# Instruction order held manual across the whole gMLP and sliding-window step, with the rotary scratch reworked to match

A Trainium2 kernel in Tile, reviewed for correctness before it was run.

## The reference

~~~python
import jax, jax.numpy as jnp
from jax import lax
import numpy as np
D_MODEL = 2048
BATCH = 1
SEQ = 256
DEPTH = 1
DEC_BATCH = 1
DEC_SEQ = 64
PAST_LEN = 256
CHUNK = 64
GMLP_CHUNK = 128
GMLP_WIDTH = D_MODEL
GMLP_GROUPS = 8
GMLP_GROUP_DIM = GMLP_WIDTH // GMLP_GROUPS
N_HEADS = 32
N_KV_HEADS = 4
HEAD_DIM = 64
Q_REP = N_HEADS // N_KV_HEADS
WINDOW = 128
WIN_CHUNKS = WINDOW // CHUNK
ROPE_THETA = 500000.0
ROT_DIM = HEAD_DIM // 4
D_FF = ((8 * D_MODEL // 3 + 255) // 256) * 256
Q_WIDTH = N_HEADS * HEAD_DIM
KV_WIDTH = N_KV_HEADS * HEAD_DIM
IN_COLS = 2 * GMLP_WIDTH + Q_WIDTH + 2 * KV_WIDTH
EPS = 1e-6
NEG = -1e30
kernel_name = "hybrid_gmlp_swa_streaming_step"
def _rmsnorm(x, g):
    xf = x.astype(jnp.float32)
    y = xf * lax.rsqrt(jnp.mean(xf * xf, axis=-1, keepdims=True) + EPS)
    return (y * g.astype(jnp.float32)).astype(x.dtype)
def _layernorm(x, g, b):
    xf = x.astype(jnp.float32)
    mu = jnp.mean(xf, axis=-1, keepdims=True)
    var = jnp.mean(jnp.square(xf - mu), axis=-1, keepdims=True)
    y = (xf - mu) * lax.rsqrt(var + EPS)
    return (y * g.astype(jnp.float32) + b.astype(jnp.float32)).astype(x.dtype)
def _partial_rope(x, pos):
    half = ROT_DIM // 2
    inv_freq = jnp.float32(ROPE_THETA) ** (-(jnp.arange(half, dtype=jnp.float32) * 2.0 / ROT_DIM))
    ang = pos[:, None] * inv_freq[None, :]
    cos = jnp.cos(ang)[:, None, :]
    sin = jnp.sin(ang)[:, None, :]
    xr = x[..., :ROT_DIM].astype(jnp.float32)
    x1, x2 = xr[..., :half], xr[..., half:]
    rot = jnp.concatenate([x1 * cos - x2 * sin, x2 * cos + x1 * sin], axis=-1)
    return jnp.concatenate([rot.astype(x.dtype), x[..., ROT_DIM:]], axis=-1)
def _project(x, norm_g, w_in):
    B, S, _ = x.shape
    xn = _rmsnorm(x, norm_g)
    h = xn @ w_in
    z = jax.nn.gelu(h[..., :2 * GMLP_WIDTH])
    u, v = z[..., :GMLP_WIDTH], z[..., GMLP_WIDTH:]
    o = 2 * GMLP_WIDTH
    q = h[..., o:o + Q_WIDTH].reshape(B, S, N_HEADS, HEAD_DIM)
    k = h[..., o + Q_WIDTH:o + Q_WIDTH + KV_WIDTH].reshape(B, S, N_KV_HEADS, HEAD_DIM)
    va = h[..., o + Q_WIDTH + KV_WIDTH:].reshape(B, S, N_KV_HEADS, HEAD_DIM)
    return xn, u, v, q, k, va
def _gmlp_mix(u, vn, ws, bs):
    B, N, L, _ = vn.shape
    i = jnp.arange(GMLP_CHUNK)
    mask = (i[None, :] // CHUNK) <= (i[:, None] // CHUNK)
    wm = (ws * mask.astype(ws.dtype))[:, :L, :L]
    vg = vn.reshape(B, N, L, GMLP_GROUPS, GMLP_GROUP_DIM)
    s = jnp.einsum('gij,bnjgc->bnigc', wm, vg) + bs[:, :L].T[None, None, :, :, None]
    return u * s.reshape(B, N, L, GMLP_WIDTH)
def _sink_softmax(s, sink):
    sk = sink.astype(jnp.float32)[:, :, None]
    m = jnp.maximum(jnp.max(s, axis=-1), sk)
    p = jnp.exp(s - m[..., None])
    den = jnp.sum(p, axis=-1) + jnp.exp(sk - m)
    return p / den[..., None]
def _swa_prompt(q, k, v, sinks):
    B, S, _, _ = q.shape
    nC = S // CHUNK
    padw = ((0, 0), (WINDOW, 0), (0, 0), (0, 0))
    kp = jnp.pad(k, padw).reshape(B, nC + WIN_CHUNKS, CHUNK, N_KV_HEADS, HEAD_DIM)
    vp = jnp.pad(v, padw).reshape(B, nC + WIN_CHUNKS, CHUNK, N_KV_HEADS, HEAD_DIM)
    kb = jnp.concatenate([kp[:, i:i + nC] for i in range(WIN_CHUNKS + 1)], axis=2)
    vb = jnp.concatenate([vp[:, i:i + nC] for i in range(WIN_CHUNKS + 1)], axis=2)
    key_chunk = jnp.arange(nC)[:, None] + jnp.repeat(jnp.arange(WIN_CHUNKS + 1), CHUNK)[None, :] - WIN_CHUNKS
    valid = key_chunk >= 0
    qg = q.reshape(B, nC, CHUNK, N_KV_HEADS, Q_REP, HEAD_DIM)
    s = jnp.einsum('bnqhrd,bnkhd->bnhrqk', qg, kb).astype(jnp.float32) * (HEAD_DIM ** -0.5)
    s = jnp.where(valid[None, :, None, None, None, :], s, NEG)
    p = _sink_softmax(s, sinks.reshape(N_KV_HEADS, Q_REP)).astype(v.dtype)
    o = jnp.einsum('bnhrqk,bnkhd->bnqhrd', p, vb)
    return o.reshape(B, S, Q_WIDTH)
def _swa_sample(q, k_all, v_all, sinks):
    B, T, _, _ = q.shape
    qg = q.reshape(B, T, N_KV_HEADS, Q_REP, HEAD_DIM)
    s = jnp.einsum('bqhrd,bkhd->bhrqk', qg, k_all).astype(jnp.float32) * (HEAD_DIM ** -0.5)
    p = _sink_softmax(s, sinks.reshape(N_KV_HEADS, Q_REP)).astype(v_all.dtype)
    o = jnp.einsum('bhrqk,bkhd->bqhrd', p, v_all)
    return o.reshape(B, T, Q_WIDTH)
def _merge_and_ffn(x, xn, a, o, w_gate, b_gate, w_branch_a, w_branch_b, w_out,
                   norm_ffn_g, w_ffn_gate, w_ffn_up, w_ffn_down):
    g = jax.nn.sigmoid(xn @ w_gate + b_gate)
    g_a, g_b = g[..., :D_MODEL], g[..., D_MODEL:]
    x = x + (g_a * (a @ w_branch_a) + g_b * (o @ w_branch_b)) @ w_out
    h = _rmsnorm(x, norm_ffn_g)
    return x + (jax.nn.silu(h @ w_ffn_gate) * (h @ w_ffn_up)) @ w_ffn_down
def setup_inputs(seed: int = 0) -> dict:
    key = jax.random.key(seed)
    ks = jax.random.split(key, 24)
    f32 = jnp.float32
    swa_len = min(WINDOW, PAST_LEN)
    def nrm(k, shape, scale):
        return jax.random.normal(k, shape, f32) * scale
    return {
        "x_prompt": nrm(ks[0], (BATCH, SEQ, D_MODEL), 1.0),
        "x_sample": nrm(ks[1], (DEC_BATCH, DEC_SEQ, D_MODEL), 1.0),
        "cache_swa_k": nrm(ks[2], (DEPTH, DEC_BATCH, swa_len, N_KV_HEADS, HEAD_DIM), 1.0),
        "cache_swa_v": nrm(ks[3], (DEPTH, DEC_BATCH, swa_len, N_KV_HEADS, HEAD_DIM), 1.0),
        "norm_mix_g": 1.0 + nrm(ks[4], (DEPTH, D_MODEL), 0.02),
        "w_in": nrm(ks[5], (DEPTH, D_MODEL, IN_COLS), D_MODEL ** -0.5),
        "gmlp_ln_g": 1.0 + nrm(ks[6], (DEPTH, GMLP_WIDTH), 0.02),
        "gmlp_ln_b": nrm(ks[7], (DEPTH, GMLP_WIDTH), 0.02),
        "gmlp_ws": nrm(ks[8], (DEPTH, GMLP_GROUPS, GMLP_CHUNK, GMLP_CHUNK), GMLP_CHUNK ** -0.5),
        "gmlp_bs": 1.0 + nrm(ks[9], (DEPTH, GMLP_GROUPS, GMLP_CHUNK), 0.1),
        "attn_sinks": nrm(ks[10], (DEPTH, N_HEADS), 0.5),
        "w_gate": nrm(ks[11], (DEPTH, D_MODEL, 2 * D_MODEL), D_MODEL ** -0.5),
        "b_gate": nrm(ks[12], (DEPTH, 2 * D_MODEL), 0.02),
        "w_branch_a": nrm(ks[13], (DEPTH, GMLP_WIDTH, D_MODEL), GMLP_WIDTH ** -0.5),
        "w_branch_b": nrm(ks[14], (DEPTH, Q_WIDTH, D_MODEL), Q_WIDTH ** -0.5),
        "w_out": nrm(ks[15], (DEPTH, D_MODEL, D_MODEL), D_MODEL ** -0.5),
        "norm_ffn_g": 1.0 + nrm(ks[16], (DEPTH, D_MODEL), 0.02),
        "w_ffn_gate": nrm(ks[17], (DEPTH, D_MODEL, D_FF), D_MODEL ** -0.5),
        "w_ffn_up": nrm(ks[18], (DEPTH, D_MODEL, D_FF), D_MODEL ** -0.5),
        "w_ffn_down": nrm(ks[19], (DEPTH, D_FF, D_MODEL), D_FF ** -0.5),
        "final_norm_g": 1.0 + nrm(ks[20], (D_MODEL,), 0.02),
    }
def reference(x_prompt, x_sample, cache_swa_k, cache_swa_v, norm_mix_g, w_in, gmlp_ln_g, gmlp_ln_b,
              gmlp_ws, gmlp_bs, attn_sinks, w_gate, b_gate, w_branch_a, w_branch_b, w_out,
              norm_ffn_g, w_ffn_gate, w_ffn_up, w_ffn_down, final_norm_g):
    Bp, S, _ = x_prompt.shape
    Bs, T, _ = x_sample.shape
    pos_p = jnp.arange(S, dtype=jnp.float32)
    pos_s = PAST_LEN + jnp.arange(T, dtype=jnp.float32)
    keep_p = min(WINDOW, S)
    xp, xs = x_prompt, x_sample
    kp_list, vp_list, ks_list, vs_list, gv_list = [], [], [], [], []
    for l in range(DEPTH):
        xn, u, v, q, k, va = _project(xp, norm_mix_g[l], w_in[l])
        q, k = _partial_rope(q, pos_p), _partial_rope(k, pos_p)
        vn = _layernorm(v, gmlp_ln_g[l], gmlp_ln_b[l])
        nb = S // GMLP_CHUNK
        a = _gmlp_mix(u.reshape(Bp, nb, GMLP_CHUNK, GMLP_WIDTH),
                      vn.reshape(Bp, nb, GMLP_CHUNK, GMLP_WIDTH), gmlp_ws[l], gmlp_bs[l]).reshape(Bp, S, GMLP_WIDTH)
        o = _swa_prompt(q, k, va, attn_sinks[l])
        xp = _merge_and_ffn(xp, xn, a, o, w_gate[l], b_gate[l], w_branch_a[l], w_branch_b[l], w_out[l],
                            norm_ffn_g[l], w_ffn_gate[l], w_ffn_up[l], w_ffn_down[l])
        kp_list.append(k[:, S - keep_p:])
        vp_list.append(va[:, S - keep_p:])
        xn_s, u_s, v_s, q_s, k_s, va_s = _project(xs, norm_mix_g[l], w_in[l])
        q_s, k_s = _partial_rope(q_s, pos_s), _partial_rope(k_s, pos_s)
        vn_s = _layernorm(v_s, gmlp_ln_g[l], gmlp_ln_b[l])
        a_s = _gmlp_mix(u_s[:, None], vn_s[:, None], gmlp_ws[l], gmlp_bs[l])[:, 0]
        k_all = jnp.concatenate([cache_swa_k[l].astype(k_s.dtype), k_s], axis=1)
        v_all = jnp.concatenate([cache_swa_v[l].astype(va_s.dtype), va_s], axis=1)
        o_s = _swa_sample(q_s, k_all, v_all, attn_sinks[l])
        xs = _merge_and_ffn(xs, xn_s, a_s, o_s, w_gate[l], b_gate[l], w_branch_a[l], w_branch_b[l], w_out[l],
                            norm_ffn_g[l], w_ffn_gate[l], w_ffn_up[l], w_ffn_down[l])
        ks_list.append(k_s)
        vs_list.append(va_s)
        gv_list.append(vn_s)
    y_prompt = _rmsnorm(xp, final_norm_g)
    y_sample = _rmsnorm(xs, final_norm_g)
    swa_k_prompt = jnp.stack(kp_list, axis=0)
    swa_v_prompt = jnp.stack(vp_list, axis=0)
    swa_k_sample = jnp.stack(ks_list, axis=0)
    swa_v_sample = jnp.stack(vs_list, axis=0)
    gmlp_v_sample = jnp.stack(gv_list, axis=0)
    return (y_prompt, y_sample, swa_k_prompt, swa_v_prompt, swa_k_sample, swa_v_sample, gmlp_v_sample)
_drawn_inputs = setup_inputs
def setup_inputs(seed=0):
    import zlib
    import numpy as np
    out = dict(_drawn_inputs(seed))
    spreads = {}
    factors = {'gmlp_ln_g': 7.773,
     'gmlp_ln_b': 7.885,
     'attn_sinks': 31.527,
     'b_gate': 8.0,
     'norm_ffn_g': 4.225,
     'final_norm_g': 23.583}
    for name, (base, spread) in spreads.items():
        noise = np.random.default_rng([zlib.crc32(name.encode()), seed]).standard_normal(out[name].shape)
        drawn = base * np.exp(spread * noise) if base else spread * noise
        out[name] = __import__('jax').numpy.asarray(drawn.astype(out[name].dtype))
    for name, factor in factors.items():
        out[name] = (out[name] * factor).astype(out[name].dtype)
    return out
~~~

## The kernel before

This version passed the check below.

~~~python
from contextlib import ExitStack
import numpy as np
import concourse.bass as bass
import concourse.tile as tile
from concourse import mybir
from concourse.masks import make_identity
from concourse._compat import with_exitstack
F32 = mybir.dt.float32
F32R = mybir.dt.float32r
AF = mybir.ActivationFunctionType
ALU = mybir.AluOpType
AX = mybir.AxisListType
PSUM = bass.MemoryType.PSUM
DRAM = bass.MemoryType.DRAM
P = 128
D = 2048
DC = D // P
T = 320
TS = 64
F = 5632
FC = F // P
W = 512
EPS = 1e-6
NPOS = 128 + T
WARM = 8
RAWS = 4
PARTS = 3
FPARTS = (16, 16, 12)
DOWN = [
    [(0, 4), (512, 4), (1024, 4), (1536, 4)],
    [(0, 4), (512, 4), (1024, 4), (1536, 2), (1792, 2)],
]
QV = [("q", 0), ("q", 1), ("v", 0), ("q", 2), ("v", 1), ("q", 3), ("v", 2), ("v", 3)]
QK0 = [14, 24, 18, 12]
NK = [64, 128, 192, 192, 192]
KC = [0, 0, 0, 64, 256]
VB = [[(6, 64)], [(0, 128)], [(0, 128), (2, 64)], [(1, 128), (3, 64)], [(4, 128), (5, 64)]]
def f32(ap):
    return ap.bitcast(F32)
def products(a):
    w_in, w_gate = a["w_in"][0], a["w_gate"][0]
    w_fg, w_fu, w_fd = a["w_ffn_gate"][0], a["w_ffn_up"][0], a["w_ffn_down"][0]
    out = [(w_in, 3 * D)]
    for c, g in QV:
        out.append((w_in, (2 if c == "q" else 1) * D + g * W))
    for w, c0 in (
        (w_gate, D), (a["w_branch_b"][0], 0), (w_in, 0), (w_gate, 0), (a["w_branch_a"][0], 0), (a["w_out"][0], 0)
    ):
        out += [(w, c0 + g * W) for g in range(4)]
    out = [(w, c0, 0, DC, 4) for w, c0 in out]
    f0 = 0
    for nf in FPARTS:
        for g in range(nf // 4):
            out += [(w, f0 * P + g * W, 0, DC, 4) for w in (w_fg, w_fu)]
        out += [(w_fd, c0, f0, nf, nt) for c0, nt in DOWN[f0 + nf == FC]]
        f0 += nf
    return out
@with_exitstack
def tile_hybrid_step(ctx: ExitStack, tc: tile.TileContext, a: dict, outs: list):
    nc = tc.nc
    y_p, y_s, ko_p, vo_p, ko_s, vo_s, gv_s = outs
    w_in, w_gate = a["w_in"][0], a["w_gate"][0]
    w_ba, w_bb, w_out = a["w_branch_a"][0], a["w_branch_b"][0], a["w_out"][0]
    w_fg, w_fu, w_fd = a["w_ffn_gate"][0], a["w_ffn_up"][0], a["w_ffn_down"][0]
    main = ctx.enter_context(tc.tile_pool(name="main", bufs=1))
    wpool = ctx.enter_context(tc.tile_pool(name="wpool", bufs=1))
    tmp = ctx.enter_context(tc.tile_pool(name="tmp", bufs=2))
    psum = ctx.enter_context(tc.tile_pool(name="psum", bufs=8, space=PSUM))
    dram = ctx.enter_context(tc.tile_pool(name="dram", bufs=1, space=DRAM))
    def bank(name):
        return psum.tile([P, 512], F32, tag="bank", name=name)
    now = [0]
    calendar = {}
    def later(slots, fn):
        calendar.setdefault(now[0] + max(1, slots), []).append(fn)
    startup = tc.manual_schedule()
    startup.__enter__()
    def pump():
        now[0] += 1
        for fn in calendar.pop(now[0], []):
            fn()
    def flush():
        while calendar:
            pump()
    def split(hi, lo, src, eng=None):
        if eng is None:
            nc.scalar.activation(hi, src, AF.Copy)
        else:
            eng.tensor_copy(hi, src)
        nc.vector.tensor_tensor(lo, src, f32(hi), op=ALU.subtract)
    plan = []
    for w, c0, k0, nk, nt in products(a):
        plan += [(w, c0, k0 + kb, nt) for kb in range(0, nk, 2)]
    raws, parts = {}, {}
    at_block = [0]
    def fetch(j):
        if j < len(plan):
            w, c0, k, nt = plan[j]
            raws[j] = wpool.tile([P, 2, W], F32, tag="raw", name=f"raw_{j}", bufs=RAWS)
            nc.sync.dma_start(
                raws[j][:, :, : nt * P],
                w[k * P : (k + 2) * P, c0 : c0 + nt * P].rearrange("(c p) m -> p c m", p=P),
            )
    def high(j, eng=None):
        if j < len(plan):
            n = plan[j][3] * P
            hi = wpool.tile([P, 2, W], F32R, tag="hi", name=f"hi_{j}", bufs=PARTS)
            parts[j] = [hi]
            if eng is None:
                nc.scalar.activation(hi[:, :, :n], raws[j][:, :, :n], AF.Copy)
            else:
                eng.tensor_copy(hi[:, :, :n], raws[j][:, :, :n])
    def low(j):
        if j < len(plan):
            n = plan[j][3] * P
            lo = wpool.tile([P, 2, W], F32R, tag="lo", name=f"lo_{j}", bufs=PARTS)
            parts[j].append(lo)
            nc.vector.tensor_tensor(
                lo[:, :, :n], raws.pop(j)[:, :, :n], f32(parts[j][0][:, :, :n]), op=ALU.subtract
            )
    def prepare(j, eng=None):
        high(j, eng)
        low(j)
    def gemm(w, c0, xh, xl, name, k0=0, nk=DC, nt=4):
        ps = [bank(f"mm_{name}_{t}") for t in range(nt)]
        for kb in range(0, nk, 2):
            j = at_block[0]
            at_block[0] += 1
            assert plan[j][1:] == (c0, k0 + kb, nt)
            ahead = j + PARTS - 1
            todo = ahead not in parts
            if todo:
                high(ahead)
            hi, lo = parts.pop(j)
            for t in range(nt):
                cols = slice(t * P, (t + 1) * P)
                for c in range(2):
                    k = kb + c
                    o = ps[t][:, :T]
                    nc.tensor.matmul(o, hi[:, c, cols], xh[:, k, :], start=(k == 0), stop=False)
                    nc.tensor.matmul(o, hi[:, c, cols], xl[:, k, :], start=False, stop=False)
                    nc.tensor.matmul(o, lo[:, c, cols], xh[:, k, :], start=False, stop=(k == nk - 1))
                if t == 1:
                    if todo:
                        low(ahead)
                    fetch(ahead + RAWS)
                if t % 2 == 1:
                    pump()
        return [p[:, :T] for p in ps]
    ident = main.tile([P, P], F32, name="ident")
    make_identity(nc, ident)
    ones = main.tile([P, P], F32, name="ones")
    nc.vector.memset(ones, 1.0)
    eps = main.tile([P, 1], F32, name="eps")
    nc.vector.memset(eps, EPS)
    tok = main.tile([P, 3, D], F32, name="tok")
    nc.gpsimd.memset(tok[TS:P, 2, :], 0.0)
    f1 = main.tile([P, DC, T], F32, name="f1")
    xh = main.tile([P, DC, T], F32R, name="xh")
    xl = main.tile([P, DC, T], F32R, name="xl")
    xs = [(i, P if i < 2 else TS) for i in range(3)]
    vecs = main.tile([96, P], F32, name="vecs")
    vec = main.tile([P, 96], F32, name="vec")
    def load_x(h):
        c = slice(h * W, (h + 1) * W)
        nc.sync.dma_start(tok[:, 0:2, c], a["x_prompt"][0][:, c].rearrange("(t p) d -> p t d", p=P))
        nc.sync.dma_start(tok[0:TS, 2, c], a["x_sample"][0][:, c])
    scrap = main.tile([P, 1], F32, name="scrap")
    nc.scalar.activation(scrap, eps, AF.Sqrt)
    nc.scalar.dma_start(vecs[0:16, :], a["norm_mix_g"][0].rearrange("(c p) -> c p", p=P))
    load_x(0)
    for j in range(RAWS):
        if j in (1, 2, 3):
            load_x(j)
        fetch(j)
    def put_vec(r0, n):
        vt = bank(f"vt_{r0}")
        nc.tensor.transpose(vt[:, 0:n], vecs[r0 : r0 + n, :], ident[r0 : r0 + n, r0 : r0 + n])
        nc.vector.tensor_copy(vec[:, r0 : r0 + n], vt[:, 0:n])
    warm = bank("warm")
    for _ in range(WARM):
        nc.tensor.matmul(warm[:, 0:P], ones, ones, start=True, stop=True)
    put_vec(0, 16)
    def rstd_from(r, var, scale, name):
        n, w = r.shape[0], r.shape[1]
        v = tmp.tile([P, w], F32, tag="e1", name="rv_" + name, bufs=4)[:n]
        t = tmp.tile([P, w], F32, tag="e1", name="rt_" + name, bufs=4)[:n]
        nc.vector.tensor_scalar(v, var, scale, EPS, op0=ALU.mult, op1=ALU.add)
        nc.scalar.activation(r, v, AF.Sqrt)
        nc.vector.reciprocal(r, r)
        nc.vector.tensor_tensor(t, v, r, op=ALU.mult)
        nc.vector.scalar_tensor_tensor(t, t, -0.5, r, ALU.mult, ALU.mult)
        nc.vector.scalar_tensor_tensor(r, t, 1.5, r, ALU.add, ALU.mult)
    ss = main.tile([P, 3, 4], F32, name="ss")
    nc.vector.memset(ss, 0.5)
    rx = main.tile([P, T], F32, name="rx")
    def squares(h, i, n):
        c = slice(h * W, (h + 1) * W)
        x = tok[:n, i, c]
        sq = bank(f"sq_{h}_{i}")[:n]
        if i < 2:
            nc.vector.scalar_tensor_tensor(
                sq, x, 1.0, x, ALU.mult, ALU.mult, accum_out=ss[:n, i, h : h + 1]
            )
        else:
            nc.scalar.activation(sq, x, AF.Square, accum_out=ss[:n, i, h : h + 1])
    rs1 = main.tile([P, 3], F32, name="rs1")
    def x_norm():
        ssum = main.tile([P, 3], F32, name="ssum")
        nc.vector.reduce_sum(ssum, ss, axis=AX.X)
        rstd_from(rs1, ssum, 1.0 / D, "x")
        diag = f1[:, 0:3, 0:P]
        for i, n in xs:
            nc.vector.tensor_scalar_mul(diag[:, i, :], ident, rs1[:, i : i + 1])
        xst["diag"] = diag
    def x_spread():
        rb = bank("rb")
        diag = xst["diag"]
        for i, n in xs:
            nc.tensor.matmul(rb[:, i * P : (i + 1) * P], ones, diag[:, i, :], start=True, stop=True)
        nc.vector.tensor_copy(rx, rb[:, :T])
    def put_rope():
        nc.vector.tensor_tensor(cos_t, cos_t, rx, op=ALU.mult)
        nc.vector.tensor_tensor(sin_t, sin_t, rx, op=ALU.mult)
    xt_d = dram.tile([P, DC, T], F32, name="xt_d")
    xst = {}
    def x_in(k):
        pt = bank(f"xt_{k}")
        for i, n in xs:
            nc.tensor.transpose(pt[:, i * P : (i + 1) * P], tok[:, i, k * P : (k + 1) * P], ident)
        gm = vec[:, k : k + 1]
        nc.scalar.activation(xh[:, k, :], pt[:, :T], AF.Copy, scale=gm)
        nc.vector.scalar_tensor_tensor(
            xl[:, k, :], pt[:, :T], gm, f32(xh[:, k, :]), ALU.mult, ALU.subtract
        )
        xst[k] = pt
    def x_keep(k):
        if k % 4 == 0:
            xst["st"] = tmp.tile([P, 4, T], F32, tag="st", name=f"st_{k}")
        nc.scalar.activation(xst["st"][:, k % 4, :], xst.pop(k)[:, :T], AF.Copy)
        if k % 4 == 3:
            nc.scalar.dma_start(xt_d[:, k - 3 : k + 1, :], xst["st"])
    x_in(0)
    prepare(0, nc.vector)
    x_in(1)
    fetch(RAWS)
    x_keep(0)
    x_in(2)
    prepare(1)
    fetch(RAWS + 1)
    for k in range(3, DC):
        later(k - 2, lambda k=k: x_keep(k - 2))
        later(k - 2, lambda k=k: x_in(k))
    for k in (DC - 2, DC - 1):
        later(k, lambda k=k: x_keep(k))
    for h in range(4):
        for i, n in xs:
            later(4 + 3 * h + i, lambda h=h, i=i, n=n: squares(h, i, n))
    later(16, x_norm)
    later(20, x_spread)
    later(21, put_rope)
    later(7, lambda: nc.scalar.dma_start(vecs[32:48, :], a["norm_ffn_g"][0].rearrange("(c p) -> c p", p=P)))
    later(18, lambda: put_vec(32, 32))
    later(19, lambda: put_vec(64, 32))
    later(7, lambda: nc.scalar.dma_start(vecs[64:96, :], a["b_gate"][0].rearrange("(c p) -> c p", p=P)))
    later(7, lambda: nc.scalar.dma_start(vecs[48:64, :], a["final_norm_g"].rearrange("(c p) -> c p", p=P)))
    attn = tc.tile_pool(name="attn", bufs=1)
    ap = attn.__enter__()
    cos_t = ap.tile([P, T], F32, name="cos_t")
    sin_t = ap.tile([P, T], F32, name="sin_t")
    sink_a = ap.tile([P, 32], F32, name="sink_a")
    ckv = ap.tile([P, 2, 256], F32, tag="qs", name="ckv")
    sink = ap.tile([P, 16], F32, name="sink")
    nsink = ap.tile([P, 16], F32, name="nsink")
    def load_small():
        nc.scalar.dma_start(cos_t, a["rope_c"])
        nc.scalar.dma_start(sin_t, a["rope_s"])
        nc.scalar.dma_start(sink_a, a["attn_sinks"][0].partition_broadcast(P))
        nc.scalar.dma_start(ckv[:, 0, :], a["cache_swa_k"][0, 0].rearrange("t h d -> t (h d)"))
        nc.scalar.dma_start(ckv[:, 1, :], a["cache_swa_v"][0, 0].rearrange("t h d -> t (h d)"))
    def put_sink():
        nc.vector.tensor_copy(sink[0:64, :], sink_a[0:64, 0:32:2])
        nc.vector.tensor_copy(sink[64:128, :], sink_a[64:128, 1:32:2])
        nc.vector.tensor_scalar_mul(nsink, sink, -1.0)
    later(6, load_small)
    later(14, put_sink)
    swp = ap.tile([P, 4, T], F32, name="swp")
    nc.gpsimd.memset(swp, 0.0)
    qr = ap.tile([P, 4, T], F32, name="qr")
    def rope_swap(nt):
        for b in (0, 64):
            nc.scalar.dma_start(swp[b : b + 8, 0:nt, :], qr[b + 8 : b + 16, 0:nt, :])
            nc.scalar.dma_start(swp[b + 8 : b + 16, 0:nt, :], qr[b : b + 8, 0:nt, :])
    def rope_turn(t0):
        t1 = tmp.tile([P, 2, T], F32, tag="st", name="rope_t1")
        cb = cos_t.unsqueeze(1).broadcast_to([P, 2, T])
        sb = sin_t.unsqueeze(1).broadcast_to([P, 2, T])
        q2 = qr[:, t0 : t0 + 2, :]
        nc.vector.tensor_tensor(q2, q2, cb, op=ALU.mult)
        nc.vector.tensor_tensor(t1, swp[:, t0 : t0 + 2, :], sb, op=ALU.mult)
        nc.vector.tensor_tensor(q2, q2, t1, op=ALU.add)
    ka = ap.tile([P, 4, NPOS], F32R, name="ka")
    kl = ap.tile([P, 4, NPOS], F32R, name="kl")
    vv = ap.tile([P, 7, 4, P], F32R, name="vv")
    vat = qr[:, 2:4, :]
    for blk in (2, 3, 5, 6):
        nc.gpsimd.memset(f32(vv[64:P, blk, :, 64:128]), 0.0)
    ck = ap.tile([P, 2, P], F32, name="ck")
    def heads(src):
        return src.rearrange("p (g d) -> p g d", g=4)
    def split_v(blk, src):
        split(vv[:, blk, :, 0:64], vv[:, blk, :, 64:128], heads(src))
    def split_v64(blk, src, b):
        for h in (0, 64):
            nc.scalar.activation(vv[h : h + 64, blk, :, 0:64], heads(src), AF.Copy)
        nc.vector.tensor_tensor(
            vv[0:64, blk, :, 64:128], heads(src), f32(vv[b : b + 64, blk, :, 0:64]), op=ALU.subtract
        )
    def rope_scale():
        nc.vector.tensor_scalar_mul(cos_t, cos_t, 0.125)
        nc.vector.tensor_scalar_mul(sin_t, sin_t, 0.125)
    def put_k(src, g, p0, n):
        b = (g % 2) * 64
        s = slice(p0, p0 + n)
        nc.scalar.activation(ka[0:64, g, s], src, AF.Copy)
        nc.scalar.activation(ka[64:128, g, s], src, AF.Copy)
        for h in (0, 64):
            nc.vector.tensor_tensor(kl[h : h + 64, g, s], src, f32(ka[b : b + 64, g, s]), op=ALU.subtract)
    def put_new_k(g):
        b = (g % 2) * 64
        put_k(qr[b : b + 64, g // 2, 0:256], g, 0, 256)
        put_k(qr[b : b + 64, g // 2, 256:T], g, 384, 64)
    def put_cached_k(g):
        b = (g % 2) * 64
        put_k(ck[b : b + 64, g // 2, :], g, 256, 128)
    def k_out():
        pk = bank("pk")
        for t in range(2):
            nc.tensor.transpose(pk[:, t * P : (t + 1) * P], qr[:, t, 128:256], ident)
            nc.tensor.transpose(pk[0:64, 256 + t * P : 256 + (t + 1) * P], qr[:, t, 256:T], ident)
        kout = tmp.tile([P, 2, 256], F32, tag="st", name="kout")
        nc.scalar.activation(kout[:, 0, :], pk[:, 0:256], AF.Copy)
        nc.scalar.activation(kout[0:64, 1, :], pk[0:64, 256:512], AF.Copy)
        nc.scalar.dma_start(ko_p[0, 0].rearrange("t h d -> t (h d)"), kout[:, 0, :])
        nc.scalar.dma_start(ko_s[0, 0].rearrange("t h d -> t (h d)"), kout[0:64, 1, :])
    def cached():
        pc = bank("pc")
        for t in range(2):
            nc.tensor.transpose(pc[:, t * P : (t + 1) * P], ckv[:, 0, t * P : (t + 1) * P], ident)
        nc.vector.tensor_copy(ck, pc[:, 0:256].rearrange("p (t k) -> p t k", t=2))
        split_v(4, ckv[:, 1, :])
    vn = {}
    def new_v(i, t0, n):
        pv = bank(f"pv_{i}")
        for t in range(2):
            nc.tensor.transpose(pv[:n, t * P : (t + 1) * P], vat[:, t, t0 : t0 + n], ident)
        v = vn[i] = tmp.tile([P, 256], F32, tag="e1", name=f"vn_{i}", bufs=4)[:n]
        nc.vector.tensor_scalar_mul(v, pv[:n, 0:256], rs1[:n, i : i + 1])
        if i > 0:
            dst = vo_p if i == 1 else vo_s
            nc.scalar.dma_start(dst[0, 0].rearrange("t h d -> t (h d)"), v)
    def v_blocks(i):
        v = vn[i]
        if i == 0:
            split_v(0, v)
            split_v64(6, v[0:64], 0)
            nc.vector.tensor_copy(vv[0:64, 1], f32(vv[64:128, 0]))
        elif i == 1:
            split_v64(2, v[0:64], 0)
            split_v64(3, v[64:128], 64)
            nc.scalar.activation(vv[64:128, 1, :, 0:64], heads(v[0:64]), AF.Copy)
            nc.vector.tensor_copy(vv[64:128, 1, :, 64:128], f32(vv[0:64, 2, :, 64:128]))
        else:
            split_v64(5, v, 0)
    ps = gemm(w_in, 3 * D, xh, xl, "kv")
    startup.__exit__(None, None, None)
    for t in range(4):
        nc.scalar.activation(qr[:, t, :], ps[t], AF.Copy)
    later(1, lambda: rope_swap(2))
    later(2, cached)
    for i, n in xs:
        later(6 + i, lambda i=i, n=n: new_v(i, i * P, n))
        later(8 + 2 * i, lambda i=i: v_blocks(i))
    later(6, lambda: rope_turn(0))
    later(9, k_out)
    later(9, rope_scale)
    for g in range(4):
        later(4 + 3 * g, lambda g=g: put_cached_k(g))
        later(10 + 2 * g, lambda g=g: put_new_k(g))
    def q_parts(g, qs):
        qv = qr.rearrange("p t (n q) -> p (t n) q", q=64)
        def hi(e):
            r = slice(64 * e, 64 * e + 64)
            nc.scalar.activation(qs[r, :, e, :], qv[r], AF.Copy)
        def lo(e):
            r, o = slice(64 * e, 64 * e + 64), slice(64 - 64 * e, 128 - 64 * e)
            nc.vector.tensor_tensor(qs[o, :, e, :], qv[r], f32(qs[r, :, e, :]), op=ALU.subtract)
        return hi, lo
    def attend(g, n, qs, st):
        nk, kc = NK[n], KC[n]
        def scores():
            sp = [bank(f"s_{g}_{n}_{i}") for i in range(2)]
            for j in range(4):
                o = sp[j // 2][:, (j % 2) * 256 : (j % 2) * 256 + nk]
                q2 = qs[:, j * 5 + n, :, :].rearrange("p e q -> p (e q)")
                nc.tensor.matmul(o, q2, ka[:, g, kc : kc + nk], start=True, stop=False)
                nc.tensor.matmul(o, q2, kl[:, g, kc : kc + nk], start=False, stop=True)
            st.update(sp=sp)
        def peak():
            sp = st["sp"]
            mx = ap.tile([P, 4], F32, tag="mx", name=f"mx_{g}_{n}", bufs=2)
            for i in range(2):
                v = sp[i].rearrange("p (j k) -> p j k", j=2)[:, :, 0:nk]
                nc.vector.reduce_max(mx[:, 2 * i : 2 * i + 2], v, axis=AX.X)
            nm = ap.tile([P, 4], F32, tag="nm", name=f"nm_{g}_{n}", bufs=2)
            nc.vector.scalar_tensor_tensor(nm, mx, -1.0, nsink[:, 4 * g : 4 * g + 4], ALU.mult, ALU.min)
            es = ap.tile([P, 4], F32, tag="es", name=f"es_{g}_{n}", bufs=2)
            nc.vector.tensor_tensor(es, sink[:, 4 * g : 4 * g + 4], nm, op=ALU.add)
            st.update(nm=nm, es=es)
        def power():
            sp, nm, es = st.pop("sp"), st["nm"], st["es"]
            pr = ap.tile([P, 4, 192], F32, tag="pr", name=f"pr_{g}_{n}")
            den = ap.tile([P, 4], F32, tag="den", name=f"den_{g}_{n}", bufs=2)
            for j in range(4):
                o = sp[j // 2][:, (j % 2) * 256 : (j % 2) * 256 + nk]
                nc.scalar.activation(
                    pr[:, j, 0:nk], o, AF.Exp, bias=nm[:, j : j + 1], accum_out=den[:, j : j + 1]
                )
            nc.scalar.activation(es, es, AF.Exp)
            st.update(pr=pr, den=den)
        def weigh(js):
            den, pr = st["den"], st["pr"]
            if js == (1, 3):
                nc.vector.tensor_tensor(den, den, st["es"], op=ALU.add)
                nc.vector.reciprocal(den, den)
            for j in js:
                p = pr[:, j, 0:nk]
                if j % 2:
                    nc.vector.tensor_scalar_mul(p, p, den[:, j : j + 1])
                else:
                    nc.scalar.activation(p, p, AF.Copy, scale=den[:, j : j + 1])
        nb = nk // 32
        def pack():
            u = ap.tile([P, 6, P], F32, tag="u", name=f"u_{g}_{n}")
            nc.vector.transpose(
                u[:, 0:nb].rearrange("p k (j r) -> p j k r", j=4),
                st["pr"][:, :, 0:nk].rearrange("p j (k c) -> p j k c", c=32),
            )
            d = st["d"] = dram.tile([6, 32, 4, P], F32, tag="pd", name=f"pd_{g}_{n}", bufs=3)
            st["u"] = u
        def spread():
            for b in range(4):
                nc.sync.dma_start(
                    st["d"][0:nb, :, b, :].rearrange("k c x -> c k x"), st["u"][32 * b : 32 * b + 32, 0:nb, :]
                )
        def gather():
            rows = st["d"].rearrange("k c b x -> (k c) (b x)")
            pf = st["pf"] = tmp.tile([P, 2, 512], F32, tag="st", name=f"pf_{g}_{n}")
            k0 = 0
            for i, (blk, kn) in enumerate(VB[n]):
                nc.sync.dma_start(pf[:kn, i, :], rows[k0 : k0 + kn, :])
                k0 += kn
        def part(low):
            if not low:
                st["mm"] = []
            for i, (blk, kn) in enumerate(VB[n]):
                src = st["pf"][:kn, i, :]
                l = vv[:, blk, g, :]
                if kn == P:
                    if not low:
                        st["ph"] = ap.tile([P, 512], F32R, tag="ph", name=f"ph_{g}_{n}")
                        nc.scalar.activation(st["ph"], src, AF.Copy)
                    else:
                        pl = ap.tile([P, 512], F32R, tag="pl", name=f"pl_{g}_{n}")
                        nc.vector.tensor_tensor(pl, src, f32(st["ph"]), op=ALU.subtract)
                        st["mm"] += [(l, st["ph"]), (l, pl)]
                else:
                    if not low:
                        st["p2"] = ap.tile([P, 512], F32R, tag="p2", name=f"p2_{g}_{n}")
                        nc.scalar.activation(st["p2"][0:64], src, AF.Copy)
                    else:
                        p2 = st["p2"]
                        nc.vector.tensor_tensor(p2[64:128], src, f32(p2[0:64]), op=ALU.subtract)
                        st["mm"] += [(l, p2)]
        def values():
            po = st["po"] = bank(f"o_{g}_{n}")
            mm = st["mm"]
            for i, (l, r) in enumerate(mm):
                nc.tensor.matmul(po, l, r, start=(i == 0), stop=(i == len(mm) - 1))
        def lower():
            st["ol"] = tmp.tile([64, 512], F32, tag="st", name=f"ol_{g}_{n}")
            nc.scalar.activation(st["ol"], st["po"][64:128], AF.Copy)
        def total():
            pov = st.pop("po").rearrange("p (e h j r) -> p e j h r", e=2, h=2, j=4)
            olv = st["ol"].rearrange("p (e h j r) -> p e j h r", e=2, h=2, j=4)
            oc = slice(4 * g, 4 * g + 4)
            tq = slice(n * 64, (n + 1) * 64)
            for e in range(2):
                nc.vector.tensor_tensor(
                    f1[64 * e : 64 * e + 64, oc, tq].rearrange("p j (h r) -> p j h r", h=2),
                    pov[0:64, e], olv[:, e], op=ALU.add
                )
        return (
            (0, scores), (1, peak), (2, power), (3, lambda: weigh((1, 3))), (4, lambda: weigh((0, 2))),
            (5, pack), (6, spread), (8, gather), (11, lambda: part(False)), (12, lambda: part(True)),
            (14, values), (15, lower), (16, total),
        )
    def q_done(g, ps):
        for t in range(4):
            nc.scalar.activation(qr[:, t, :], ps[t], AF.Copy)
        qs = ap.tile([P, 20, 2, 64], F32R, tag="qs", name=f"qs_{g}")
        hi, lo = q_parts(g, qs)
        later(1, lambda: rope_swap(4))
        later(5, lambda: rope_turn(0))
        later(7, lambda: rope_turn(2))
        at = QK0[g]
        later(at - 5, lambda: hi(0))
        later(at - 4, lambda: lo(0))
        later(at - 3, lambda: hi(1))
        later(at - 2, lambda: lo(1))
        for n in range(5):
            for dt, step in attend(g, n, qs, {}):
                later(at + 5 * n + dt, step)
    bst = main.tile([P, 3, 4, 6], F32, name="bst")
    def v_done(g, ps):
        vst = {}
        for t in range(4):
            v = tmp.tile([P, T], F32, tag="e1", name=f"v_{g}_{t}", bufs=4)
            nc.vector.tensor_tensor(v, ps[t], rx, op=ALU.mult)
            def curve(v=v):
                nc.scalar.activation(v, v, AF.Gelu_apprx_tanh)
            def turn(t=t, v=v):
                pt = vst[t] = bank(f"vt_{g}_{t}")
                for i, n in xs:
                    nc.tensor.transpose(pt[:n, i * P : (i + 1) * P], v[:, i * P : i * P + n], ident)
            def put(t=t):
                pt = vst.pop(t)
                c = slice((4 * g + t) * P, (4 * g + t + 1) * P)
                nc.vector.tensor_copy(tok[:, 0:2, c], pt[:, 0:256].rearrange("p (i c) -> p i c", i=2))
                nc.scalar.activation(tok[0:64, 2, c], pt[0:64, 256:384], AF.Copy)
            later(1, curve)
            later(3 + t, turn)
            later(4 + t, put)
        def stats():
            for i, n in xs:
                nc.vector.bn_stats(bst[:n, i, g, :], tok[:n, i, g * W : (g + 1) * W])
        later(9, stats)
    for c, g in QV:
        if c == "q":
            q_done(g, gemm(w_in, 2 * D + g * W, xh, xl, f"q{g}"))
        else:
            v_done(g, gemm(w_in, D + g * W, xh, xl, f"v{g}"))
    late = {}
    def open_late():
        attn.__exit__(None, None, None)
        lp = ctx.enter_context(tc.tile_pool(name="late", bufs=1))
        late["pool"] = lp
        late["yh"] = lp.tile([P, DC, T], F32R, name="yh")
        late["yl"] = lp.tile([P, DC, T], F32R, name="yl")
        late["mv"] = lp.tile([P, 3, 2], F32, name="mv")
        late["rv"] = lp.tile([P, 3], F32, name="rln")
    def split_o(m):
        for k in range(m, m + 2):
            split(late["yh"][:, k, :], late["yl"][:, k, :], f1[:, k, :])
    def v_aggr():
        mv, rv = late["mv"], late["rv"]
        nc.vector.memset(mv, 1.0)
        for i, n in xs:
            nc.vector.bn_aggr(mv[:n, i, :], bst[:n, i].rearrange("p a b -> p (a b)"))
        rstd_from(rv, mv[:, :, 1], 1.0, "v")
    def v_load(g):
        c = slice(g * W, (g + 1) * W)
        gb = late["pool"].tile([P, 2, W], F32, tag="gb", name=f"gb_{g}", bufs=2)
        nc.scalar.dma_start(gb[:, 0, :], a["gmlp_ln_g"][0, c].partition_broadcast(P))
        nc.scalar.dma_start(gb[:, 1, :], a["gmlp_ln_b"][0, c].partition_broadcast(P))
        late["gb", g] = gb
    def v_norm(g, i, n):
        mv, rv, gb = late["mv"], late["rv"], late["gb", g]
        v = tok[:n, i, g * W : (g + 1) * W]
        nc.vector.tensor_scalar(v, v, mv[:n, i, 0:1], rv[:n, i : i + 1], op0=ALU.subtract, op1=ALU.mult)
        nc.vector.tensor_tensor(v, v, gb[:n, 0, :], op=ALU.mult)
        nc.vector.tensor_tensor(v, v, gb[:n, 1, :], op=ALU.add)
    def load_ws():
        lp = late["pool"]
        late["wst"] = lp.tile([P, 8, P], F32, name="wst")
        late["bsb"] = lp.tile([P, 8, P], F32, name="bsb")
        late["wsr"] = tmp.tile([P, 8, P], F32, tag="st", name="wsr")
        nc.scalar.dma_start(late["wsr"], a["gmlp_ws"][0].rearrange("g i j -> i g j"))
        nc.scalar.dma_start(late["bsb"], a["gmlp_bs"][0].partition_broadcast(P))
    def turn_ws(h):
        pw = bank(f"pw_{h}")
        for g in range(4):
            nc.tensor.transpose(pw[:, g * P : (g + 1) * P], late["wsr"][:, 4 * h + g, :], ident)
        nc.vector.tensor_copy(late["wst"][:, 4 * h : 4 * h + 4, :], pw.rearrange("p (g i) -> p g i", g=4))
        if h == 1:
            nc.vector.memset(late["wst"][64:128, :, 0:64], 0.0)
    at = 19
    later(at - 2, open_late)
    for k in range(0, DC, 2):
        later(at - 2 + k // 2 + 1, lambda k=k: split_o(k))
    later(at + 3, v_aggr)
    for g in range(4):
        later(at + max(1, 9 * g - 2), lambda g=g: v_load(g))
        for i, n in xs:
            later(at + 6 + 9 * g + 3 * i, lambda g=g, i=i, n=n: v_norm(g, i, n))
    later(at + 43, lambda: nc.scalar.dma_start(gv_s[0, 0], tok[0:64, 2, :]))
    later(at + 36, load_ws)
    later(at + 40, lambda: turn_ws(0))
    later(at + 41, lambda: turn_ws(1))
    def sigmoid(dst, ps, b0, g):
        for t in range(4):
            m = 4 * g + t
            z = dst(m)
            nc.vector.tensor_tensor(z, ps[t], rx, op=ALU.mult)
            nc.scalar.activation(z, z, AF.Sigmoid, bias=vec[:, b0 + m : b0 + m + 1])
    ps = gemm(w_gate, D, xh, xl, "gb0")
    gate0 = tmp.tile([P, 4, T], F32, tag="st", name="gate0")
    def gate_b(m):
        return gate0[:, m, :] if m < 4 else f1[:, m, :]
    sigmoid(gate_b, ps, 80, 0)
    for g in range(1, 4):
        sigmoid(gate_b, gemm(w_gate, D + g * W, xh, xl, f"gb{g}"), 80, g)
    flush()
    yh, yl = late["yh"], late["yl"]
    for g in range(4):
        ps = gemm(w_bb, g * W, yh, yl, f"bb{g}")
        for t in range(4):
            m = 4 * g + t
            nc.vector.tensor_tensor(f1[:, m, :], ps[t], gate_b(m), op=ALU.mult)
    wst, bsb = late["wst"], late["bsb"]
    s_t = {}
    def spatial(m):
        gr = m // 2
        c = slice(m * P, (m + 1) * P)
        sp = bank(f"sg_{m}")
        for i in range(2):
            nc.tensor.matmul(sp[:, i * P : (i + 1) * P], tok[:, i, c], wst[:, gr, :], start=True, stop=True)
        nc.tensor.matmul(sp[:, 256:T], tok[:, 2, c], wst[:, gr, 0:64], start=True, stop=True)
        if m % 4 == 0:
            s_t["s"] = tmp.tile([P, 4, T], F32, tag="st", name=f"s_{m}")
        s = s_t["s"][:, m % 4, :]
        nc.vector.tensor_tensor(
            s[:, 0:256].rearrange("p (i k) -> p i k", i=2),
            sp[:, 0:256].rearrange("p (i k) -> p i k", i=2),
            bsb[:, gr, :].unsqueeze(1).broadcast_to([P, 2, P]),
            op=ALU.add,
        )
        nc.vector.tensor_tensor(s[:, 256:T], sp[:, 256:T], bsb[:, gr, 0:64], op=ALU.add)
    def apply(m, u, s):
        nc.vector.tensor_tensor(u, u, s, op=ALU.mult)
        split(yh[:, m, :], yl[:, m, :], u)
    for g in range(4):
        for t in range(4):
            later(6 + 2 * t, lambda m=4 * g + t: spatial(m))
        ps = gemm(w_in, g * W, xh, xl, f"u{g}")
        for t in range(4):
            u = tmp.tile([P, T], F32, tag="e1", name=f"u_{4 * g + t}", bufs=4)
            nc.vector.tensor_tensor(u, ps[t], rx, op=ALU.mult)
            nc.scalar.activation(u, u, AF.Gelu_apprx_tanh)
            later(1 + t, lambda m=4 * g + t, u=u, s=s_t["s"][:, t, :]: apply(m, u, s))
    ga = tok.rearrange("p i d -> p (i d)")[:, 0 : DC * T].rearrange("p (m t) -> p m t", m=DC)
    for g in range(4):
        sigmoid(lambda m: ga[:, m, :], gemm(w_gate, g * W, xh, xl, f"ga{g}"), 64, g)
    def mix(m, e):
        nc.vector.tensor_tensor(e, e, f1[:, m, :], op=ALU.add)
        split(xh[:, m, :], xl[:, m, :], e)
    flush()
    for g in range(4):
        ps = gemm(w_ba, g * W, yh, yl, f"ba{g}")
        for t in range(4):
            m = 4 * g + t
            e = tmp.tile([P, T], F32, tag="e1", name=f"m_{m}", bufs=4)
            nc.vector.tensor_tensor(e, ps[t], ga[:, m, :], op=ALU.mult)
            later(1 + t, lambda m=m, e=e: mix(m, e))
    later(5, lambda: nc.scalar.dma_start(f1, xt_d))
    acc = late["pool"].tile([P, T], F32, name="acc")
    r2 = late["pool"].tile([P, T], F32, name="r2")
    def ffn_in(m):
        x1 = f1[:, m, :]
        gm = vec[:, 32 + m : 33 + m]
        nc.scalar.activation(yh[:, m, :], x1, AF.Copy, scale=gm)
        nc.vector.scalar_tensor_tensor(yl[:, m, :], x1, gm, f32(yh[:, m, :]), ALU.mult, ALU.subtract)
        sq = tmp.tile([P, T], F32, tag="e1", name=f"sq_{m}", bufs=4)
        if m == 0:
            nc.scalar.activation(acc, x1, AF.Square)
        else:
            nc.scalar.activation(sq, x1, AF.Square)
            nc.vector.tensor_tensor(acc, acc, sq, op=ALU.add)
    for g in range(4):
        ps = gemm(w_out, g * W, xh, xl, f"wo{g}")
        for t in range(4):
            m = 4 * g + t
            nc.vector.tensor_tensor(f1[:, m, :], ps[t], f1[:, m, :], op=ALU.add)
            later(1 + t, lambda m=m: ffn_in(m))
    def ffn_norm():
        pss = bank("pss")
        nc.tensor.matmul(pss[:, :T], ones, acc, start=True, stop=True)
        rstd_from(r2, pss[:, :T], 1.0 / D, "f")
    later(6, ffn_norm)
    def act(m, e, s):
        nc.vector.tensor_tensor(e, e, s, op=ALU.mult)
        split(xh[:, m, :], xl[:, m, :], e)
    sqs = {}
    def out_square(m):
        x2 = f1[:, m, :]
        if m == 0:
            nc.scalar.activation(acc, x2, AF.Square)
        else:
            sqs[m] = tmp.tile([P, T], F32, tag="e1", name=f"ysq_{m}", bufs=4)
            nc.scalar.activation(sqs[m], x2, AF.Square)
            if m < DC - 1:
                nc.vector.tensor_tensor(acc, acc, sqs[m], op=ALU.add)
    def out_gain(m):
        x2 = f1[:, m, :]
        nc.scalar.activation(x2, x2, AF.Copy, scale=vec[:, 48 + m : 49 + m])
    def out_turn(m, act=False):
        c = slice(m * P, (m + 1) * P)
        pt = bank(f"y_{m}")
        for i, n in xs:
            nc.tensor.transpose(pt[:n, i * P : (i + 1) * P], f1[:, m, i * P : i * P + n], ident)
        pv = pt[:, 0:256].rearrange("p (i c) -> p i c", i=2)
        if act:
            nc.scalar.activation(tok[:, 0:2, c], pv, AF.Copy)
            nc.scalar.activation(tok[0:64, 2, c], pt[0:64, 256:384], AF.Copy)
        else:
            nc.vector.tensor_copy(tok[:, 0:2, c], pv)
            nc.vector.tensor_copy(tok[0:64, 2, c], pt[0:64, 256:384])
    f0 = 0
    for nf in FPARTS:
        for g in range(nf // 4):
            c0 = f0 * P + g * W
            ps = gemm(w_fg, c0, yh, yl, f"fg{f0 + 4 * g}")
            sg = tmp.tile([P, 4, T], F32, tag="st", name=f"sg_{f0 + 4 * g}")
            for t in range(4):
                nc.vector.tensor_tensor(sg[:, t, :], ps[t], r2, op=ALU.mult)
                nc.scalar.activation(sg[:, t, :], sg[:, t, :], AF.Silu)
            ps = gemm(w_fu, c0, yh, yl, f"fu{f0 + 4 * g}")
            for t in range(4):
                e = tmp.tile([P, T], F32, tag="e1", name=f"h_{f0 + 4 * g + t}", bufs=4)
                nc.vector.tensor_tensor(e, ps[t], r2, op=ALU.mult)
                later(1 + t, lambda m=4 * g + t, e=e, s=sg[:, t, :]: act(m, e, s))
        last = f0 + nf == FC
        if last:
            nc.scalar.activation(scrap, eps, AF.Sqrt)
        for c0, nt in DOWN[last]:
            ps = gemm(w_fd, c0, xh, xl, f"fd{f0}_{c0}", k0=f0, nk=nf, nt=nt)
            for t in range(nt):
                m = c0 // P + t
                nc.vector.tensor_tensor(f1[:, m, :], ps[t], f1[:, m, :], op=ALU.add)
                if last and m < DC - 2:
                    later(1 + 2 * t, lambda m=m: out_square(m))
                    later(1 + 2 * t, lambda m=m: out_gain(m))
                    later(2 + 2 * t, lambda m=m: out_turn(m))
        f0 += nf
    flush()
    for m in (DC - 2, DC - 1):
        out_square(m)
    pss = bank("pss_y")
    for i, n in xs:
        for j, q in enumerate((acc, sqs[DC - 1])):
            nc.tensor.matmul(
                pss[:n, 2 * i : 2 * i + 2], q[:, i * P : i * P + n], ones[:, 0:2], start=(j == 0), stop=(j == 1)
            )
    sfs = late["pool"].tile([P, 3], F32, name="sfs")
    r3 = late["pool"].tile([P, 3], F32, name="r3")
    nc.vector.memset(sfs, 1.0)
    for m in (DC - 2, DC - 1):
        out_gain(m)
        out_turn(m, act=True)
    nc.vector.tensor_copy(sfs[:, 0:2], pss[:, 0:4:2])
    nc.vector.tensor_copy(sfs[0:TS, 2:3], pss[0:TS, 4:5])
    rstd_from(r3, sfs, 1.0 / D, "y")
    for h in range(2):
        c = slice(h * D // 2, (h + 1) * D // 2)
        for i, n in xs:
            y = tok[:n, i, c]
            if i == 1:
                nc.scalar.activation(y, y, AF.Copy, scale=r3[:n, i : i + 1])
            else:
                nc.vector.tensor_scalar_mul(y, y, r3[:n, i : i + 1])
            dst = y_p[0][i * P : (i + 1) * P, c] if i < 2 else y_s[0][:, c]
            (nc.scalar if i == 1 else nc.sync).dma_start(dst, y)
_INS = [
    "x_prompt", "x_sample", "cache_swa_k", "cache_swa_v", "norm_mix_g", "w_in", "gmlp_ln_g", "gmlp_ln_b",
    "gmlp_ws", "gmlp_bs", "attn_sinks", "w_gate", "b_gate", "w_branch_a", "w_branch_b", "w_out",
    "norm_ffn_g", "w_ffn_gate", "w_ffn_up", "w_ffn_down", "final_norm_g",
]
_OUTS = [
    ((1, 256, 2048), "float32"),
    ((1, 64, 2048), "float32"),
    ((1, 1, 128, 4, 64), "float32"),
    ((1, 1, 128, 4, 64), "float32"),
    ((1, 1, 64, 4, 64), "float32"),
    ((1, 1, 64, 4, 64), "float32"),
    ((1, 1, 64, 2048), "float32"),
]
def _rope_tables():
    half = 8
    inv = np.float32(500000.0) ** (-(np.arange(half, dtype=np.float32) * np.float32(2.0) / np.float32(16)))
    ang = np.arange(T, dtype=np.float32)[None, :] * inv.astype(np.float32)[:, None]
    c = np.ones((P, T), np.float32)
    s = np.zeros((P, T), np.float32)
    for b in (0, 64):
        for o, sign in ((0, -1.0), (half, 1.0)):
            c[b + o : b + o + half] = np.cos(ang.astype(np.float64))
            s[b + o : b + o + half] = sign * np.sin(ang.astype(np.float64))
    return {"rope_c": c, "rope_s": s}
def kernel(**inputs):
    import concourse.bacc as _bacc
    from concourse.bass_utils import run_bass_kernel_spmd as _run
    nc = _bacc.Bacc("TRN2", target_bir_lowering=False, num_devices=1)
    host = {n: np.ascontiguousarray(inputs[n]) for n in _INS}
    host.update(_rope_tables())
    arrays, aps = {}, {}
    for name, arr in host.items():
        arrays[f"in_{name}_dram"] = arr
        aps[name] = nc.dram_tensor(
            f"in_{name}_dram", arr.shape, mybir.dt.from_np(arr.dtype), kind="ExternalInput"
        ).ap()
    outs = []
    for i, (shape, dtype) in enumerate(_OUTS):
        dt = mybir.dt.from_np(np.dtype(dtype))
        outs.append(nc.dram_tensor(f"out_{i}_dram", shape, dt, kind="ExternalOutput").ap())
    with tile.TileContext(nc) as tc:
        tile_hybrid_step(tc, aps, outs)
    r = _run(nc, [arrays], core_ids=[0])
    return tuple(r.results[0][f"out_{i}_dram"] for i in range(len(_OUTS)))
~~~

## The change

The kernel already issued its startup in the order written, under `tc.manual_schedule()`. This version keeps that mode to the end, so the hand-made calendar of `later(...)` slots decides the order of every engine rather than the Tile scheduler. The rotary step drops its `rope_t1` scratch from the two-slot `st` ring and multiplies `swp` by the sine table in place, so the ring serves only the attention staging tiles in that phase.

~~~diff
--- before.py
+++ after.py
@@ -72,10 +72,9 @@
     now = [0]
     calendar = {}
     def later(slots, fn):
         calendar.setdefault(now[0] + max(1, slots), []).append(fn)
-    startup = tc.manual_schedule()
-    startup.__enter__()
+    ctx.enter_context(tc.manual_schedule())
     def pump():
         now[0] += 1
         for fn in calendar.pop(now[0], []):
             fn()
@@ -291,15 +290,14 @@
         for b in (0, 64):
             nc.scalar.dma_start(swp[b : b + 8, 0:nt, :], qr[b + 8 : b + 16, 0:nt, :])
             nc.scalar.dma_start(swp[b + 8 : b + 16, 0:nt, :], qr[b : b + 8, 0:nt, :])
     def rope_turn(t0):
-        t1 = tmp.tile([P, 2, T], F32, tag="st", name="rope_t1")
         cb = cos_t.unsqueeze(1).broadcast_to([P, 2, T])
         sb = sin_t.unsqueeze(1).broadcast_to([P, 2, T])
-        q2 = qr[:, t0 : t0 + 2, :]
+        q2, s2 = qr[:, t0 : t0 + 2, :], swp[:, t0 : t0 + 2, :]
         nc.vector.tensor_tensor(q2, q2, cb, op=ALU.mult)
-        nc.vector.tensor_tensor(t1, swp[:, t0 : t0 + 2, :], sb, op=ALU.mult)
-        nc.vector.tensor_tensor(q2, q2, t1, op=ALU.add)
+        nc.vector.tensor_tensor(s2, s2, sb, op=ALU.mult)
+        nc.vector.tensor_tensor(q2, q2, s2, op=ALU.add)
     ka = ap.tile([P, 4, NPOS], F32R, name="ka")
     kl = ap.tile([P, 4, NPOS], F32R, name="kl")
     vv = ap.tile([P, 7, 4, P], F32R, name="vv")
     vat = qr[:, 2:4, :]
@@ -372,9 +370,8 @@
             nc.vector.tensor_copy(vv[64:128, 1, :, 64:128], f32(vv[0:64, 2, :, 64:128]))
         else:
             split_v64(5, v, 0)
     ps = gemm(w_in, 3 * D, xh, xl, "kv")
-    startup.__exit__(None, None, None)
     for t in range(4):
         nc.scalar.activation(qr[:, t, :], ps[t], AF.Copy)
     later(1, lambda: rope_swap(2))
     later(2, cached)
~~~

## The check

The check is the build for the chip, then a run in the instruction-level simulator with its race detector on. The run must end, and the outputs must be finite and agree with the reference within bounds. The ways it can end:

A. it passes
B. a data race: two accesses to the same memory (SBUF, PSUM or DRAM) that nothing orders, a PSUM bank conflict among them
C. a semaphore race: a wait that different increments can meet, or an increment or clear that is not ordered with a wait and can change what the wait sees
D. deadlock or hang: instructions wait on each other for ever, whether the build finds the cycle, the simulator stops, or the run times out
E. NaN or inf turns up in an output or on the way
F. wrong values: finite, but they differ from the reference by more than the check allows
G. a read of memory that was never written or still holds another tile's data, or an access out of bounds
H. the build refuses the kernel: no space, an operand or instruction that the hardware rules do not allow, or a check of the builder such as low-precision accumulation
I. the chip stops the program with an error

## The review, before the run

The traced instructions are unchanged apart from `rope_turn`. The new risk is that written order cannot be rearranged to free a slot. It is enough that, for each tag, the tiles live between first write and last access, in written order, never exceed `bufs`. A full `gemm` pumps 16 slots, so `kv` ends at 16, q0 32, q1 48, v0 64, q2 80, v1 96, q3 112, v2 128, v3 144 and gb0 160. With `QK0`, the attention groups start at s = 46..66, 72..92, 98..118 and 124..144, in steps of 5.

**`st`, two slots (least trusted).** `pf` lives s+8 to s+12 and `ol` s+15 to s+16. The next chunk's `pf` lives s+13 to s+17, so the peak is two, also across group seams (`ol` of 66 at 81–82 beside `pf` of 72 at 80–84). The old `rope_t1` would have been a third tile at slot 87, beside `pf` of 77 (85–89) and `ol` of 72 (87–88); it is gone. `kout` sits alone at 25. `gate0` is first written after slot 160, where the last `total` ran, and lasts through bb0. `wsr` (199–204) is the second. Each `s_m` and FFN `sg` tile is finished by slot 4 of a following gemm, before the next one starts.

**PSUM `bank`, eight slots.** A gemm holds four, and its callers drain them before the next gemm. Scores hold two (s to s+2), `po` one (s+14 to s+16) and a v transpose one. In slot D+4+t, `put(t)` is registered before `turn(t+1)`, so only one transpose bank is live. The bound is 4+2+1+1 = 8. Later users take one bank at a time within a slot, and the final `pss` plus a `y_m` bank fit easily.

**`qs`, one slot.** `ckv` is last read at 18, and `qs_0` is first written at 41. The last scores read `qs` at 66, 92 and 118; the next `hi(0)` writes at 67, 93 and 119. This is tight, but in order.

**Other attention tags.** `pr` lives s+2 to s+5, `u` s+5 to s+6, `ph` and `p2` s+11 to s+14, `pl` s+12 to s+14; each repeats after five slots. `nm`, `es` and `den` have two slots and end within the chunk. `pd` lives s+6 to s+8 with three.

**`e1`, four slots.** `vn` peaks at two (22–28). Each v, u, mix or FFN set is exactly four, used up within the first six slots of the next gemm. `rstd_from` and the square tiles run when the ring has room.

**Weights.** At block j, `high(j+2)` makes three `hi` tiles live after `hi(j-1)` was last read. `low` follows the same count. `fetch(ahead + RAWS)` comes after `raws.pop`, giving four raws.

**Pool change.** `open_late` runs at 161; the last access to an `attn` tile is `values` at 158. `gb` loads at 164, 170, 179 and 188 need `gb_0` free after 175 and `gb_1` after 184, which holds.

**Dataflow into running gemms.** `mix` and `ffn_in` write chunks 12–15 in slots 1–4, before blocks 6 and 7 read them. For the 12-chunk FFN part, `act` writes chunks 8–11 before blocks 4 and 5. The `f1` reload at slot 5 follows the last `mix`. Every dependency points backwards in written order, so in-order queues cannot form a cycle, including `sync`, which mixes weight loads with `spread` and `gather`.

**Rotary values.** `s2` overwrites `swp` in place with the same access pattern. Rows outside the rotated 16 are zero and their sine is zero, so they stay zero. Each `rope_swap(nt)` rewrites all rotated rows of the tiles the next turns use; `rope_turn(0)` and `rope_turn(2)` touch different tiles, so nothing is multiplied twice. Tile orders the later DMA write after the vector access. `rope_scale` at 25 still follows the key turn at 22.

**PSUM accumulation.** The two score groups in one bank finish one after the other, so the second start flag cannot damage an open group; this is the bank-wide clearing the Trainium skill's PSUM page describes. Shapes, dtypes and numerics are otherwise unchanged.

Remaining doubts are closing and opening pools inside the manual region, and the never-written `sq_0`, which takes no slot.

A 0.88, B 0.02, C 0.01, D 0.05, E 0.005, F 0.01, G 0.01, H 0.01, I 0.005

Forecast: A

## The result

The version passed the check.

## An earlier try

An earlier version of this change deadlocked:

~~~text
DeadlockException: Deadlock detected!
Tile rope_t1_2266 (needed by I-2268, InstTensorTensor from kernel.py::299) is waiting for a slot of tag 'st' of pool 'tmp' (bufs=2); all of that tag's slots are held by ol_1_0_2251, pf_1_1_2207.
Tile raw_50_2313 (needed by I-2314, InstDMACopy from kernel.py::99) is waiting for a slot of tag 'raw' of pool 'wpool' (bufs=4); all of that tag's slots are held by raw_46_2101, raw_47_2154, raw_48_2205, raw_49_2249.
If the tiles on a line above must be live at the same time, raise bufs= for their tag or give some of them another tag.
  line 822, in kernel: with tile.TileContext(nc) as tc:
~~~

From that version to this one:

~~~diff
--- before.py
+++ after.py
@@ -291,13 +291,12 @@
             nc.scalar.dma_start(swp[b : b + 8, 0:nt, :], qr[b + 8 : b + 16, 0:nt, :])
             nc.scalar.dma_start(swp[b + 8 : b + 16, 0:nt, :], qr[b : b + 8, 0:nt, :])
     def rope_turn(t0):
-        t1 = tmp.tile([P, 2, T], F32, tag="st", name="rope_t1")
         cb = cos_t.unsqueeze(1).broadcast_to([P, 2, T])
         sb = sin_t.unsqueeze(1).broadcast_to([P, 2, T])
-        q2 = qr[:, t0 : t0 + 2, :]
+        q2, s2 = qr[:, t0 : t0 + 2, :], swp[:, t0 : t0 + 2, :]
         nc.vector.tensor_tensor(q2, q2, cb, op=ALU.mult)
-        nc.vector.tensor_tensor(t1, swp[:, t0 : t0 + 2, :], sb, op=ALU.mult)
-        nc.vector.tensor_tensor(q2, q2, t1, op=ALU.add)
+        nc.vector.tensor_tensor(s2, s2, sb, op=ALU.mult)
+        nc.vector.tensor_tensor(q2, q2, s2, op=ALU.add)
     ka = ap.tile([P, 4, NPOS], F32R, name="ka")
     kl = ap.tile([P, 4, NPOS], F32R, name="kl")
     vv = ap.tile([P, 7, 4, P], F32R, name="vv")
~~~

## Which parts matter

Each of these was run through the same check:

- the change without its part at lines 76 to 77 (from `startup = tc.manual_schedule()`) of the kernel before: was refused by the build ("AssertionError: manual_schedule region(s) left open at end of walk: [69] /   line 822, in kernel: with tile.TileContext(nc) as tc:")
- the change without its part at lines 295 to 301 (from `t1 = tmp.tile([P, 2, T], F32, tag="st", name="rope_t1")`) of the kernel before: deadlocked ("DeadlockException: Deadlock detected! / Tile rope_t1_2266 (needed by I-2268, InstTensorTensor from kernel.py::299) is waiting for a slot of tag 'st' of pool 'tmp' (bufs=2); all of that tag's slots are held by ol_1_0_2251, pf_1_1_2207. / Tile raw_50_2313 (needed by I-2314, InstDMACopy from kernel.py::99) is waiting for a slot of tag 'raw' of pool 'wpool' (bufs=4); all of that tag's slots are held by raw_46_2101, raw_47_2154, raw_48_2205, raw_49_2249.")

## Why

The change does two things, and the first needs the second: it holds every engine to written order for the whole kernel, and it takes one tile out of a two-slot ring.

**The `st` ring decides it.** Each full `gemm` pumps 16 slots, so `kv`, q0, q1, v0 and q2 end at slots 16, 32, 48, 64 and 80. Group 1 starts attending at 48 + 24 = 72, so its chunks 0 and 1 start at 72 and 77.

- `gather` writes `pf_1_1` in slot 85. Its last read is `part(True)` on the vector engine, in slot 89.
- `lower` writes `ol_1_0` in slot 87. Its reader is `total`, on the vector engine, in slot 88.
- `q_done(2)` registered `later(7, lambda: rope_turn(2))` at slot 80, so that turn also falls in slot 87. It comes after `lower`, which was registered at 48.

In the earlier try the first write of `rope_t1` therefore stood after both holders' first writes and before their last reads. It needed a third slot of `bufs=2`. It is a vector instruction, and both releasing reads are vector instructions written later. In fixed order they cannot pass it.

The tool names exactly those holders: `ol_1_0_2251, pf_1_1_2207`. The message's second line follows from the first. `raw_50` is fetched in block 44, after `low(46)`, and `low(46)` is a vector subtract traced after slot 88. It sits behind the stuck multiply, so `raw_46` is never freed.

The same turns elsewhere fit. q1's turn at 53 meets no other `st` tile, and its turn at 55 meets one `pf`. q2's first turn, at 85, meets `pf_1_1` alone. At 119 `total` frees `ol_2_1` before `rope_turn(2)` in the same slot. One collision was enough.

The version before passed with `rope_t1` because the manual region ended after `kv`. Later ready work such as `total` and `part` could then be scheduled past the waiting tile. Putting the scratch back under full manual order deadlocked again with the same message.

**The in-place product.** `nc.vector.tensor_tensor(s2, s2, sb, op=ALU.mult)` destroys `swp`, so every turn needs fresh rows. `rope_swap(2)` precedes the key turn of tiles 0–1, and `rope_swap(4)` precedes the query turns of tiles 0–1 and 2–3. Rows outside the rotated 16 hold the memset zero times a zero sine, so they stay zero. With `rope_swap(2)` in `q_done`, tiles 2–3 of `swp` would hold only the memset zero, and those query tiles would lose their sine term (not run).

**Closing the region.** `ctx.enter_context(tc.manual_schedule())` is closed by the function's own `ExitStack`, before the `TileContext` exits. Leaving out that part restored `startup.__enter__()` with no matching exit. The build refused it with "manual_schedule region(s) left open at end of walk".

**Other rings.** The passing run shows that written order fits `bank`, `e1`, `qs`, `hi`, `lo` and `raw`. `qs` is tight: the last scores of group 0 read it in slot 66, and `hi(0)` of group 1 writes it in 67. An offset one step smaller in `QK0` for group 1 would put the writer in the reader's slot; whether that still builds was not run.

**Not settled.** No run kept the scratch under a third `st` slot. No run left out only the removal of `startup.__exit__`. No timing of either version is shown.

## On a chip

The simulator pass says nothing about whether fixed order is faster on a chip; no timing is shown. For the in-place sine product, the Trainium skill's page "VectorE: DVE Perf Modes" warns of partly overlapping operands in two-port modes and gives `tensor_tensor` no such mode; here output and input are the same pattern, as they already were for `q2`. No chip run is shown.

## The review in hindsight

The forecast was right. The step that decided it was the count of live `st` tiles: "The old `rope_t1` would have been a third tile at slot 87, beside `pf` of 77 (85–89) and `ol` of 72 (87–88); it is gone." The deadlock of the earlier try names those two holders, so the slot arithmetic at that collision was exact.

One thing was left unsaid. The review did not explain why a third tile was harmless before: outside the manual region the releasing reads could be scheduled past the waiting write. It also listed pools closed and opened inside the manual region as a doubt; the version before already opened `attn` inside its manual region, and the run settled the closing of `attn` and the opening of `late`.

## What to carry to other kernels

When a region's order is changed from scheduled to manual, recount every tag: compare the tiles live between first write and last access, in written order, with `bufs`. Count operations that fall in the same calendar slot in the order they were registered. A ring that worked under a reordering scheduler can deadlock when the releasing reads stand behind the waiting write on the same engine. Taking a short-lived scratch out of the ring removes its part in such a collision; then check that nothing still needs the old contents of the buffer overwritten in its place, and that it is refilled before each use.
